# Ordering of the vector engine's running sums between consecutive weight sets in the projection stage

A Trainium2 kernel in raw Bass, reviewed for correctness before it was run.

## The reference

~~~python
import math
import jax, jax.numpy as jnp
from jax import lax
import numpy as np
D_MODEL = 1024
BATCH = 1
SEQ = 2048
DEPTH = 1
SSM_HEADS = 16
SSM_HEAD_DIM = 64
SSM_INNER = SSM_HEADS * SSM_HEAD_DIM
SSM_GROUPS = 4
SSM_HEADS_PER_GROUP = SSM_HEADS // SSM_GROUPS
SSM_STATE = 128
SSM_CONV = 4
SSM_CHUNK = 128
SSM_CONV_DIM = SSM_INNER + 2 * SSM_GROUPS * SSM_STATE
ATTN_HEAD_DIM = 64
ATTN_SLOTS = 8
ATTN_PATTERNS = ((128, 1), (512, 4), (2048, 16))
ATTN_GROUPS = len(ATTN_PATTERNS)
ATTN_Q_WIDTH = ATTN_GROUPS * ATTN_SLOTS * ATTN_HEAD_DIM
ATTN_KV_WIDTH = ATTN_SLOTS * ATTN_HEAD_DIM
ATTN_BLOCK = 128
SC_WIDTH = 512
SC_CONV = 3
N_BRANCH = 3
NORM_EPS = 1e-6
SPLITS = (
    SSM_INNER,
    SSM_CONV_DIM,
    SSM_HEADS,
    ATTN_Q_WIDTH,
    ATTN_KV_WIDTH,
    ATTN_KV_WIDTH,
    ATTN_KV_WIDTH,
    SC_WIDTH,
    SC_WIDTH,
    SC_WIDTH,
    SC_WIDTH,
    N_BRANCH * D_MODEL,
)
IN_WIDTH = sum(SPLITS)
SPLIT_OFFSETS = tuple(int(o) for o in np.cumsum(SPLITS)[:-1])
kernel_name = "hybrid_ssd_dilated_attn_shortconv"
def rms_norm(x, w):
    xf = x.astype(jnp.float32)
    y = xf * lax.rsqrt(jnp.mean(xf * xf, axis=-1, keepdims=True) + NORM_EPS)
    return (y * w.astype(jnp.float32)).astype(x.dtype)
def causal_depthwise_conv(x, w):
    k_width = w.shape[0]
    return lax.conv_general_dilated(
        x, w[:, None, :].astype(x.dtype), window_strides=(1,),
        padding=((k_width - 1, 0),), dimension_numbers=("NWC", "WIO", "NWC"),
        feature_group_count=x.shape[-1])
def ssd_scan(xdt, a, b_in, c_in):
    bsz, s = xdt.shape[:2]
    n_chunks = s // SSM_CHUNK
    def chunks(t):
        return jnp.moveaxis(t.reshape(bsz, n_chunks, SSM_CHUNK, *t.shape[2:]), 1, 0)
    causal = jnp.tril(jnp.ones((SSM_CHUNK, SSM_CHUNK), dtype=bool))[None, :, :, None, None]
    def step(state, inp):
        xc, ac, bc, cc = inp
        cs = jnp.cumsum(ac, axis=1)
        seg = cs[:, :, None] - cs[:, None, :]
        lmat = jnp.exp(jnp.where(causal, seg, -jnp.inf))
        cb = jnp.einsum("blgn,bsgn->blsg", cc, bc)
        y_diag = jnp.einsum("blsg,blsgj,bsgjp->blgjp", cb, lmat, xc)
        y_off = jnp.einsum("blgn,bgjpn,blgj->blgjp", cc, state, jnp.exp(cs))
        decay = jnp.exp(cs[:, -1:] - cs)
        new_state = (state * jnp.exp(cs[:, -1])[..., None, None]
                     + jnp.einsum("blgn,blgj,blgjp->bgjpn", bc, decay, xc))
        return new_state, y_diag + y_off
    state0 = jnp.zeros((bsz, SSM_GROUPS, SSM_HEADS_PER_GROUP, SSM_HEAD_DIM, SSM_STATE), jnp.float32)
    _, ys = lax.scan(step, state0, (chunks(xdt), chunks(a), chunks(b_in), chunks(c_in)))
    return jnp.moveaxis(ys, 0, 1).reshape(xdt.shape)
def ssd_branch(z, xbc, dt_raw, conv_w, conv_b, dt_bias, a_log, d_skip, norm_w):
    bsz, s, _ = xbc.shape
    xbc = jax.nn.silu(causal_depthwise_conv(xbc, conv_w) + conv_b.astype(xbc.dtype))
    gn = SSM_GROUPS * SSM_STATE
    xs = xbc[..., :SSM_INNER].astype(jnp.float32).reshape(
        bsz, s, SSM_GROUPS, SSM_HEADS_PER_GROUP, SSM_HEAD_DIM)
    b_in = xbc[..., SSM_INNER:SSM_INNER + gn].astype(jnp.float32).reshape(bsz, s, SSM_GROUPS, SSM_STATE)
    c_in = xbc[..., SSM_INNER + gn:].astype(jnp.float32).reshape(bsz, s, SSM_GROUPS, SSM_STATE)
    dt = jax.nn.softplus(dt_raw.astype(jnp.float32) + dt_bias.astype(jnp.float32))
    dt = dt.reshape(bsz, s, SSM_GROUPS, SSM_HEADS_PER_GROUP)
    a_neg = -jnp.exp(a_log.astype(jnp.float32)).reshape(SSM_GROUPS, SSM_HEADS_PER_GROUP)
    y = ssd_scan(xs * dt[..., None], dt * a_neg, b_in, c_in)
    y = y + xs * d_skip.astype(jnp.float32).reshape(SSM_GROUPS, SSM_HEADS_PER_GROUP, 1)
    yg = y.reshape(bsz, s, SSM_INNER) * jax.nn.silu(z.astype(jnp.float32))
    yg = yg.reshape(bsz, s, SSM_GROUPS, SSM_INNER // SSM_GROUPS)
    yg = yg * lax.rsqrt(jnp.mean(yg * yg, axis=-1, keepdims=True) + NORM_EPS)
    yg = yg.reshape(bsz, s, SSM_INNER) * norm_w.astype(jnp.float32)
    return yg.astype(z.dtype)
def dilated_window_attention(q, k, v, window, dilation):
    bsz, s, h, dh = q.shape
    n_back = window // dilation
    length = s // dilation
    n_blocks = -(-length // ATTN_BLOCK)
    padded = n_blocks * ATTN_BLOCK
    def residues(t):
        return t.reshape(bsz, length, dilation, h, dh).transpose(0, 2, 1, 3, 4)
    qr = jnp.pad(residues(q), ((0, 0), (0, 0), (0, padded - length), (0, 0), (0, 0)))
    qb = qr.reshape(bsz, dilation, n_blocks, ATTN_BLOCK, h, dh)
    def key_blocks(t):
        tr = jnp.pad(residues(t), ((0, 0), (0, 0), (ATTN_BLOCK, padded - length), (0, 0), (0, 0)))
        tr = tr.reshape(bsz, dilation, n_blocks + 1, ATTN_BLOCK, h, dh)
        return jnp.concatenate([tr[:, :, :-1], tr[:, :, 1:]], axis=3)
    kb = key_blocks(k)
    vb = key_blocks(v)
    q_idx = jnp.arange(ATTN_BLOCK)[:, None] + ATTN_BLOCK
    k_idx = jnp.arange(2 * ATTN_BLOCK)[None, :]
    diff = q_idx - k_idx
    band = (diff >= 0) & (diff <= n_back)
    key_pos = jnp.arange(n_blocks)[:, None] * ATTN_BLOCK - ATTN_BLOCK + k_idx
    valid = band[None] & (key_pos >= 0)[:, None, :]
    scores = jnp.einsum("brnqhd,brnkhd->brnhqk", qb, kb) * (ATTN_HEAD_DIM ** -0.5)
    scores = jnp.where(valid[None, None, :, None], scores, -jnp.inf)
    m = jnp.max(scores, axis=-1, keepdims=True)
    p = jnp.exp(scores - m)
    den = jnp.sum(p, axis=-1)
    o = jnp.einsum("brnhqk,brnkhd->brnqhd", p, vb) / jnp.moveaxis(den, -1, -2)[..., None]
    lse = jnp.moveaxis(m[..., 0] + jnp.log(den), -1, -2)
    o = o.reshape(bsz, dilation, padded, h, dh)[:, :, :length]
    o = o.transpose(0, 2, 1, 3, 4).reshape(bsz, s, h, dh)
    lse = lse.reshape(bsz, dilation, padded, h)[:, :, :length]
    lse = lse.transpose(0, 2, 1, 3).reshape(bsz, s, h)
    return o, lse
def attention_branch(q, k, v):
    bsz, s, _ = q.shape
    qf = q.astype(jnp.float32).reshape(bsz, s, ATTN_GROUPS, ATTN_SLOTS, ATTN_HEAD_DIM)
    kf = k.astype(jnp.float32).reshape(bsz, s, ATTN_SLOTS, ATTN_HEAD_DIM)
    vf = v.astype(jnp.float32).reshape(bsz, s, ATTN_SLOTS, ATTN_HEAD_DIM)
    outs, lses = [], []
    for g, (window, dilation) in enumerate(ATTN_PATTERNS):
        o, lse = dilated_window_attention(qf[:, :, g], kf, vf, window, dilation)
        outs.append(o)
        lses.append(lse)
    weights = jax.nn.softmax(jnp.stack(lses, axis=0), axis=0)
    out = jnp.sum(weights[..., None] * jnp.stack(outs, axis=0), axis=0)
    return out.reshape(bsz, s, ATTN_KV_WIDTH).astype(q.dtype)
def hybrid_layer(x, norm_pre, norm_post, w_in, ssm_conv_w, ssm_conv_b, dt_bias, a_log,
                 d_skip, ssm_norm, sc_conv_w, p_ssm, p_attn, p_sc, w_out):
    bsz, s, _ = x.shape
    h = rms_norm(x, norm_pre)
    proj = h @ w_in.astype(h.dtype)
    (z, xbc, dt_raw, q, k, v, g_attn, u, b_sc, c_sc, g_sc, merge) = jnp.split(
        proj, SPLIT_OFFSETS, axis=-1)
    y_ssm = ssd_branch(z, xbc, dt_raw, ssm_conv_w, ssm_conv_b, dt_bias, a_log, d_skip, ssm_norm)
    y_attn = attention_branch(q, k, v) * jax.nn.silu(g_attn)
    y_sc = b_sc * causal_depthwise_conv(c_sc * u, sc_conv_w) * jax.nn.silu(g_sc)
    gates = jax.nn.sigmoid(merge.astype(jnp.float32)).reshape(bsz, s, N_BRANCH, D_MODEL)
    merged = (gates[:, :, 0] * (y_ssm @ p_ssm.astype(y_ssm.dtype)).astype(jnp.float32)
              + gates[:, :, 1] * (y_attn @ p_attn.astype(y_attn.dtype)).astype(jnp.float32)
              + gates[:, :, 2] * (y_sc @ p_sc.astype(y_sc.dtype)).astype(jnp.float32))
    out = merged.astype(x.dtype) @ w_out.astype(x.dtype)
    return x + rms_norm(out, norm_post)
def setup_inputs(seed: int = 0) -> dict:
    key = jax.random.key(seed)
    ks = jax.random.split(key, 16)
    def nrm(k, shape, scale):
        return jax.random.normal(k, shape, jnp.float32) * scale
    x = nrm(ks[0], (BATCH, SEQ, D_MODEL), 1.0)
    norm_pre = 1.0 + nrm(ks[1], (DEPTH, D_MODEL), 0.05)
    norm_post = 1.0 + nrm(ks[2], (DEPTH, D_MODEL), 0.05)
    w_in = nrm(ks[3], (DEPTH, D_MODEL, IN_WIDTH), D_MODEL ** -0.5)
    ssm_conv_w = nrm(ks[4], (DEPTH, SSM_CONV, SSM_CONV_DIM), SSM_CONV ** -0.5)
    ssm_conv_b = nrm(ks[5], (DEPTH, SSM_CONV_DIM), 0.01)
    dt0 = jnp.exp(jax.random.uniform(ks[6], (DEPTH, SSM_HEADS), jnp.float32,
                                     math.log(1e-3), math.log(1e-1)))
    dt_bias = dt0 + jnp.log(-jnp.expm1(-dt0))
    a_log = jnp.log(jax.random.uniform(ks[7], (DEPTH, SSM_HEADS), jnp.float32, 1.0, 16.0))
    d_skip = 1.0 + nrm(ks[8], (DEPTH, SSM_HEADS), 0.05)
    ssm_norm = 1.0 + nrm(ks[9], (DEPTH, SSM_INNER), 0.05)
    sc_conv_w = nrm(ks[10], (DEPTH, SC_CONV, SC_WIDTH), SC_CONV ** -0.5)
    p_ssm = nrm(ks[11], (DEPTH, SSM_INNER, D_MODEL), SSM_INNER ** -0.5)
    p_attn = nrm(ks[12], (DEPTH, ATTN_KV_WIDTH, D_MODEL), ATTN_KV_WIDTH ** -0.5)
    p_sc = nrm(ks[13], (DEPTH, SC_WIDTH, D_MODEL), SC_WIDTH ** -0.5)
    w_out = nrm(ks[14], (DEPTH, D_MODEL, D_MODEL), D_MODEL ** -0.5)
    return {"x": x, "norm_pre": norm_pre, "norm_post": norm_post, "w_in": w_in,
            "ssm_conv_w": ssm_conv_w, "ssm_conv_b": ssm_conv_b, "dt_bias": dt_bias,
            "a_log": a_log, "d_skip": d_skip, "ssm_norm": ssm_norm, "sc_conv_w": sc_conv_w,
            "p_ssm": p_ssm, "p_attn": p_attn, "p_sc": p_sc, "w_out": w_out}
def reference(x, norm_pre, norm_post, w_in, ssm_conv_w, ssm_conv_b, dt_bias, a_log,
              d_skip, ssm_norm, sc_conv_w, p_ssm, p_attn, p_sc, w_out):
    for i in range(DEPTH):
        x = hybrid_layer(x, norm_pre[i], norm_post[i], w_in[i], ssm_conv_w[i], ssm_conv_b[i],
                         dt_bias[i], a_log[i], d_skip[i], ssm_norm[i], sc_conv_w[i],
                         p_ssm[i], p_attn[i], p_sc[i], w_out[i])
    return x
_drawn_inputs = setup_inputs
def setup_inputs(seed=0):
    import zlib
    import numpy as np
    out = dict(_drawn_inputs(seed))
    spreads = {}
    factors = {'ssm_conv_b': 6.037, 'd_skip': 9.164}
    for name, (base, spread) in spreads.items():
        noise = np.random.default_rng([zlib.crc32(name.encode()), seed]).standard_normal(out[name].shape)
        drawn = base * np.exp(spread * noise) if base else spread * noise
        out[name] = __import__('jax').numpy.asarray(drawn.astype(out[name].dtype))
    for name, factor in factors.items():
        out[name] = (out[name] * factor).astype(out[name].dtype)
    return out
~~~

## The kernel before

This version failed with a data race:

~~~text
RaceCondition: Single-core race (core 0)
WRITE(work) without proper synchronization with prior op READ(work) which is DVE instruction #169, but this WRITE is only synchronized with DVE instructions through #168.
Prior Instruction I-12791 : DVE TensorTensor wait:S[p_sums_r2]>=88 out=[dt.float32@p_stage_set+1024:[[4096, 128], [1, 512]]] in=[dt.float32@p_acc_set+512:[[4096, 128], [1, 512]], dt.float32@work_set+2568:[[4096, 128], [1, 512]]] op=AluOpType.add  update:S[p_sums_r2]++1
Current Instruction I-12794 : DVE TensorTensor wait:S[p_p1_r]>=14 out=[dt.float32@work_set+2568:[[4096, 128], [1, 512]]] in=[dt.float32@p_acc_set+1024:[[4096, 128], [1, 512]], dt.float32@work_set+2056:[[4096, 128], [1, 512]]] op=AluOpType.add  update:S[p_sums_r2]++1
~~~

Parts that the change does not touch are left out, as marked.

~~~python
import itertools
from contextlib import ExitStack
import concourse.bass as bass
from concourse import mybir
F32 = mybir.dt.float32
F32R = mybir.dt.float32r
ALU = mybir.AluOpType
ACT = mybir.ActivationFunctionType
P = 128
SEQ, DM = 2048, 1024
KC = DM // P
TILES = SEQ // P
BANK = 512
SPANS = SEQ // BANK
HEADS, HDIM, GROUPS, STATE = 16, 64, 4, 128
SSM = HEADS * HDIM
HALF = SEQ // 2
GW = SSM // GROUPS
SLOTS, PATTERNS = 8, ((128, 1), (512, 4), (2048, 16))
KV = SLOTS * HDIM
PAIR = 2 * HDIM
OUT_W = HDIM + 1
SC = 512
EPS = 1e-6
NEG = -1e30
C_Z = 0
C_XBC = C_Z + SSM
C_DT = C_XBC + SSM + 2 * GROUPS * STATE
C_Q = C_DT + HEADS
C_G = C_Q + 3 * KV + 2 * KV
C_U = C_G + KV
C_B, C_C, C_GSC = C_U + SC, C_U + 2 * SC, C_U + 3 * SC
C_MERGE = C_U + 4 * SC
IN_W = C_MERGE + 3 * DM
class Scope:
# ... lines 36 to 38 left out
    def sb(self, name, shape, dt=F32):
        return self.stack.enter_context(self.nc.sbuf_tensor(name, shape, dt))
    def ps(self, name, shape, dt=F32):
        return self.stack.enter_context(self.nc.psum_tensor(name, shape, dt))
    def sem(self, name):
        return self.stack.enter_context(self.nc.semaphore(name))
    def cleared_sem(self, name):
        self.cleared.append(self.nc.alloc_semaphore(name=name))
# ... lines 47 to 55 left out
PRODUCTS = SUMS = 7
FIRST_HALF = (("gates", 12), ("kv", 4), ("g", 2), ("q", 6), ("xbc", 8), ("sc", 8), ("z", 4))
SECOND_HALF = (("z", 4), ("q", 6), ("xbc", 8), ("sc", 8), ("kv", 4), ("g", 2))
SETS = [(kind, i, half) for half, kinds in enumerate((FIRST_HALF, SECOND_HALF)) for kind, n in kinds for i in range(n)]
NSETS = len(SETS)
TURN = sum(n for _, n in FIRST_HALF)
B11, B21, B12, B22 = range(4)
PAD = 4
# ... lines 64 to 87 left out
def projection_stage(nc, w, d, kept, wt, v, v_all, ident, eps):
    BPREP, TSTEP, DT, CHAIN = 1, 9, (41, 44), 46
    with ExitStack() as stack:
# ... lines 91 to 134 left out
        sums_made, first_hi, hi_made, w_made, prod = (
            cleared("p_" + n) for n in ("sums_r", "first_hi", "hi_r", "w_made", "prod"))
        p1_made, mixed_in = cleared("p_p1_r"), cleared("p_sums_r2")
        stored = cleared_sems("p_stored", 4)
        posted, post_made, step = cleared("p_posted"), cleared("p_post_r"), cleared("p_step")
# ... lines 140 to 167 left out
        with nc.Block() as block:
            @block.sync
            def _(sp):
# ... lines 171 to 175 left out
                def store_set(u):
# ... lines 177 to 197 left out
                    else:
                        for m in range(2):
                            if kind in ("gates", "kv"):
                                sp.wait_ge(mixed_in, SUMS * u + 6 + m)
                            else:
                                sp.wait_ge(posted, before(u, posted_by_act) + m + 1)
# ... lines 204 to 356 left out
            def _(pe):
# ... lines 358 to 381 left out
                for u in range(NSETS):
                    half = SETS[u][2]
                    for k in range(PRODUCTS):
# ... lines 385 to 388 left out
                        if k == 0 and u:
                            pe.wait_ge(mixed_in, SUMS * u - 2)
                        if k == 1 and u:
                            pe.wait_ge(mixed_in, SUMS * u - 1)
                        if k == 3 and u:
                            pe.wait_ge(mixed_in, SUMS * u)
                        if k == 4:
                            pe.wait_ge(p1_made, u + 1)
                        if k == 5:
                            pe.wait_ge(mixed_in, SUMS * u + 1)
                        if k == 6:
                            pe.wait_ge(mixed_in, SUMS * u + 4)
                        for c in range(4):
                            hi, lo = (x[:, k, c * P:(c + 1) * P] for x in (w_hi, w_lo))
# ... lines 403 to 433 left out
            def _(act):
# ... lines 435 to 467 left out
                def product_one(u):
                    act.wait_ge(prod, PRODUCTS * u + 1)
                    if u:
                        act.wait_ge(mixed_in, SUMS * u - 2)
                    act.activation(p1 if u else p1_first, acc[:, X], ACT.Copy).then_inc(p1_made, 1)
                def split_weight(u, k):
# ... lines 474 to 479 left out
                def finish(u, m):
                    kind, i, half = SETS[u]
                    if kind in ("z", "g"):
                        at = stage[:, u % 2 * 2 + m]
                        act.wait_ge(mixed_in, SUMS * u + 6 + m)
                        act.activation(at, at, ACT.Silu).then_inc(posted, 1)
                    elif kind == "q":
                        r = PATTERNS[(2 * i + m) // 4][1]
                        act.wait_ge(mixed_in, SUMS * u + 6 + m)
                        wait_stage(act, u, m)
                        act.activation(stage[:, m].bitcast(F32R).rearrange("p (r m) -> p r m", r=r),
# ... lines 491 to 495 left out
                    elif kind == "sc" and i % 2 and m == 0:
                        act.wait_ge(mixed_in, SUMS * u + 7)
                        act.activation(body[1], body[1], ACT.Silu).then_inc(posted, 1)
                def split_loaded(k):
                    act.wait_ge(op_loaded[k], 16)
                    act.activation(op_flat(k, 0), op_flat(k, 1).bitcast(F32), ACT.Copy).then_inc(op_hi[k], 1)
                for u in range(NSETS):
                    late = u and SETS[u - 1][0] == "xbc"
                    product_one(u)
                    for k in range(PRODUCTS):
                        if u + 1 < NSETS:
                            split_weight(u + 1, k)
                        if k == 0:
                            if BPREP <= u < BPREP + 8:
                                j = u - BPREP
                                square(8 + j, (bx_loaded, 16 * (j + 1)), work[:, :DM], conv[1])
                            if u == 0:
                                act.wait_ge(t_made, 3)
                                split_op(3, b_raw[B12])
                                act.wait_ge(t_made, 4)
                                split_op(6, b_raw[B21])
                        if u and k == (2 if late else 0):
                            finish(u - 1, 0)
                        if u and k == (4 if late else 0):
                            finish(u - 1, 1)
                        if u == TURN - 1 and k >= 2:
                            split_loaded(k - 2)
                        if u == TURN and k < 2:
                            split_loaded(k + 5)
                        if k == 0 and u - 1 in DT:
                            half = SETS[u][2]
                            act.wait_ge(dt_prod, half + 1)
                            act.wait_ge(post_made, before(u, posted_by_dve))
                            if half:
                                act.wait_ge(dt_turned, 1)
                            act.activation(dt_rows.rearrange("p (b n) -> p b n", b=2), acc[:2 * HEADS, CV:CV + 2], ACT.Copy
                                           ).then_inc(dt_taken, 1)
                        if u == CHAIN and k == 1:
                            act.wait_ge(chain_dve, 1)
                            act.activation(t1, t1, ACT.Exp, scale=-1.0).then_inc(chain_act, 1)
                            act.wait_ge(consts_loaded, 16 * 11)
                            act.activation(alog_b[:], alog_b[:], ACT.Exp).then_inc(chain_act, 1)
                        if u == CHAIN and k == 6:
                            act.wait_ge(chain_dve, 2)
                            act.activation(t3, t2, ACT.Ln).then_inc(chain_act, 1)
                        if u == CHAIN + 1 and k == 4:
                            act.wait_ge(cs_prod, 1)
                            act.activation(v["ecs"], ps_cs, ACT.Exp).then_inc(chain_act, 1)
                            act.activation(v["elast"], ps_last, ACT.Exp).then_inc(chain_act, 1)
                        if u == CHAIN + 1 and k == 6:
                            act.wait_ge(chain_dve, 10)
                            act.activation(t1, t0, ACT.Exp).then_inc(chain_act, 1)
                act.wait_ge(unit_loaded, 32)
                act.wait_ge(prod, PRODUCTS * NSETS - 1)
                act.activation(w_hi[:].rearrange("p k n -> p (k n)")[:, 2 * DM:3 * DM], raw[1].rearrange("p c n -> p (c n)"),
                               ACT.Copy).then_inc(unit_hi, 1)
                act.wait_ge(b12_loaded, 16)
                act.activation(op_flat(3, 0), op_flat(3, 1).bitcast(F32), ACT.Copy).then_inc(b12_hi, 1)
                for m in range(2):
                    finish(NSETS - 1, m)
            @block.vector
            def _(dve):
                tt, ts, stt = dve.tensor_tensor, dve.tensor_scalar, dve.scalar_tensor_tensor
                steps = itertools.count(1)
                def scale(n, x):
                    at = slice(n, n + 1)
                    dve.wait_ge(std_made, n + 1)
                    dve.reciprocal(rstd[:, at], std[:, at]).then_inc(rstd_made, 1)
                    dve.wait_ge(rstd_made, n + 1)
                    ts(x, x, rstd[:, at], None, ALU.mult).then_inc(scaled, 1)
                def evacuate(group):
                    dve.wait_ge(turned, group + 1)
                    for c in range(1, KC, 2):
                        ts(blocks_of[group][:, c * BANK:(c + 1) * BANK], acc[:, c], w_pre[:, c:c + 1], None, ALU.mult
                           ).then_inc(ev_dve, 1)
                def lo_of(k, of, use):
                    dve.wait_ge(op_hi[k], use)
                    tt(op_flat(k, 1), of, op_flat(k, 0).bitcast(F32), ALU.subtract).then_inc(op_ready[k], 1)
                def lo_loaded(k):
                    lo_of(k, op_flat(k, 1).bitcast(F32), 2)
                for n in range(4):
                    scale(n, x_tile(n))
                dve.wait_ge(pre_loaded, 16)
                evacuate(0)
                for n in range(4, 8):
                    scale(n, x_tile(n))
                lo_of(0, b_raw[B11], 1)
                evacuate(1)
                dve.wait_ge(ev_act, 8)
                dve.wait_ge(ev_dve, 8)
                dve.wait_ge(op_ready[0], 1)
                tt(b_raw[B11], b_raw[B12], b_raw[B11], ALU.subtract).then_inc(t_made, 1)
                dve.wait_ge(t_made, 1)
                tt(t2_raw, b_raw[B22], b_raw[B11], ALU.subtract).then_inc(t_made, 1)
                lo_of(1, t2_raw, 1)
                lo_of(2, b_raw[B11], 1)
                tt(b_raw[B12], b_raw[B12], b_raw[B22], ALU.subtract).then_inc(t_made, 1)
                lo_of(3, b_raw[B12], 1)
                dve.wait_ge(op_ready[4], 1)
                dve.wait_ge(t_made, 2)
                tt(b_raw[B21], b_raw[B21], t2_raw, ALU.subtract).then_inc(t_made, 1)
                def convolve(u, m, taps):
                    kind, i, half = SETS[u]
                    b = 2 * i + m
                    if taps[0] == 3:
                        if (kind, i) == ("xbc", 0):
                            dve.wait_ge(halo_made, 2)
                            dve.wait_ge(consts_loaded, 16 * 11)
                        else:
                            dve.wait_ge(posted, before(u - 1, posted_by_act) + m + 1)
                        dve.tensor_copy(pre[m][:, 1:PAD], halo[:, b, :3]).then_inc(step, 1)
                        dve.wait_ge(step, next(steps))
                        dve.wait_ge(mixed_in, SUMS * u + 6 + m)
                        if half == 0:
                            dve.tensor_copy(halo[:, b, :3], pre[m][:, HALF + 1:HALF + PAD])
                        ts(conv[m], body[m], cw[:, b, 3:4], cb[:, b:b + 1], ALU.mult, ALU.add).then_inc(step, 1)
                    for tap in taps:
                        if tap < 3:
                            dve.wait_ge(step, next(steps))
                            stt(conv[m], pre[m][:, tap + 1:tap + 1 + HALF], cw[:, b, tap:tap + 1], conv[m], ALU.mult, ALU.add
                                ).then_inc(step if tap else post_made, 1)
                def finish(u):
                    kind, i, half = SETS[u]
                    done = before(u, posted_by_dve)
                    if kind == "q":
                        for m in range(2):
                            r = PATTERNS[(2 * i + m) // 4][1]
                            dve.wait_ge(posted, before(u, posted_by_act) + m + 1)
                            wait_stage(dve, u, 2 + m)
                            tt(stage[:, 2 + m].bitcast(F32R).rearrange("p (r m) -> p r m", r=r),
                               body[m].rearrange("p (m r) -> p r m", r=r), stage[:, m].rearrange("p (r m) -> p r m", r=r),
                               ALU.subtract).then_inc(post_made, 1)
                    elif kind == "xbc":
                        convolve(u, 0, (1, 0))
                        convolve(u, 1, (3, 2, 1, 0))
                    elif kind == "sc" and i % 2 == 0:
                        f = i // 2
                        tap = lambda t: scw[:, f, t:t + 1]
                        dve.wait_ge(mixed_in, SUMS * u + 7)
                        tt(body[0], body[0], body[1], ALU.mult).then_inc(post_made, 1)
                        dve.tensor_copy(pre[0][:, 2:PAD], halo_sc[:, f]).then_inc(step, 1)
                        dve.wait_ge(step, next(steps))
                        dve.wait_ge(post_made, done + 1)
                        if half == 0:
                            dve.tensor_copy(halo_sc[:, f], pre[0][:, HALF + 2:HALF + PAD])
                        if f == 0:
                            dve.wait_ge(posted, before(u, posted_by_act))
                        ts(conv[0], body[0], tap(2), None, ALU.mult).then_inc(step, 1)
                        for back in (1, 2):
                            dve.wait_ge(step, next(steps))
                            stt(conv[0], pre[0][:, PAD - back:PAD - back + HALF], tap(2 - back), conv[0], ALU.mult, ALU.add
                                ).then_inc(step if back == 1 else post_made, 1)
                    elif kind == "sc":
                        dve.wait_ge(mixed_in, SUMS * u + 6)
                        dve.wait_ge(post_made, done)
                        tt(body[0], conv[0], body[0], ALU.mult).then_inc(post_made, 1)
                        dve.wait_ge(posted, before(u, posted_by_act) + 1)
                        dve.wait_ge(post_made, done + 1)
                        wait_stage(dve, u, u % 2 * 2)
                        tt(stage[:, u % 2 * 2], body[0], body[1], ALU.mult).then_inc(post_made, 1)
                for u in range(NSETS):
                    kind, i, half = SETS[u]
                    t_now, u_now = (t_sum, u_sum) if u else (t_first, u_first)
                    if u == TURN:
                        lo_loaded(3)
                        lo_loaded(4)
                    if u:
                        finish(u - 1)
                    if BPREP <= u < BPREP + 8:
                        scale(8 + u - BPREP, work[:, :DM])
                    if TSTEP <= u < TSTEP + 4:
                        c = u - TSTEP
                        part = lambda b: work[:, b * BANK:(b + 1) * BANK]
                        dve.wait_ge(tb_loaded, 16 * (c + 1))
                        tt(part(B11), part(B12), part(B11), ALU.subtract).then_inc(tb_made, 1)
                        tt(part(B12), part(B12), part(B22), ALU.subtract).then_inc(tb_made, 1)
                        dve.wait_ge(tb_made, 4 * c + 2)
                        tt(part(B22), part(B22), part(B11), ALU.subtract).then_inc(tb_made, 1)
                        dve.wait_ge(tb_made, 4 * c + 3)
                        tt(part(B21), part(B21), part(B22), ALU.subtract).then_inc(tb_made, 1)
                    if u == CHAIN:
                        dve.wait_ge(dt_made, 4)
                        stt(t1, t0, -1.0, t0, ALU.mult, ALU.max).then_inc(chain_dve, 1)
                    if u == CHAIN + 1:
                        dve.wait_ge(chain_act, 3)
                        ts(t2, t2, -1.0, None, ALU.add).then_inc(chain_dve, 1)
                        dve.wait_ge(chain_dve, 3)
                        ts(v["dt"], t2, 0.0, None, ALU.is_equal).then_inc(chain_dve, 1)
                        dve.wait_ge(chain_dve, 4)
                        tt(t3, t3, v["dt"], ALU.add)
                        tt(t2, t2, v["dt"], ALU.add).then_inc(chain_dve, 1)
                        dve.wait_ge(chain_dve, 5)
                        dve.reciprocal(t2, t2)
                        tt(t3, t3, t1, ALU.mult).then_inc(chain_dve, 1)
                        dve.wait_ge(chain_dve, 6)
                        tt(t3, t3, t2, ALU.mult).then_inc(chain_dve, 1)
                        dve.wait_ge(chain_dve, 7)
                        stt(v["dt"], t0, 0.0, t3, ALU.max, ALU.add).then_inc(step, 1)
                        dve.wait_ge(step, next(steps))
                        stt(v["a"].rearrange("p (c h) -> p c h", h=HEADS), v["dt"].rearrange("p (c h) -> p c h", h=HEADS), -1.0,
                            alog_b[:].unsqueeze(1).to_broadcast([P, TILES, HEADS]), ALU.mult, ALU.mult).then_inc(chain_dve, 1)
                    if u == CHAIN + 2:
                        dve.wait_ge(chain_act, 6)
                        tt(v["wdec"], v["dt"], t1, ALU.mult).then_inc(chain_dve, 1)
                    dve.wait_ge(prod, PRODUCTS * u + 2)
                    dve.wait_ge(p1_made, u + 1)
                    tt(t_now, acc[:, R0], p1 if u else p1_first, ALU.add).then_inc(mixed_in, 1)
                    if u == TURN:
                        lo_loaded(5)
                    dve.wait_ge(prod, PRODUCTS * u + 3)
                    dve.wait_ge(mixed_in, SUMS * u + 1)
                    tt(u_now, acc[:, R1], t_now, ALU.add).then_inc(mixed_in, 1)
                    if u == 0:
                        lo_of(6, b_raw[B21], 1)
                    if u == TURN:
                        lo_loaded(6)
                    if u == CHAIN + 2:
                        dve.wait_ge(cs_turned, 1)
                        dve.tensor_copy(tail, ps_dt).then_inc(cs_taken, 1)
                    dve.wait_ge(prod, PRODUCTS * u + 4)
                    dve.wait_ge(mixed_in, SUMS * u + 2)
                    if not padded(kind):
                        wait_stage(dve, u, u % 2 * 2 + 1)
                    elif u == TSTEP + 9:
                        dve.wait_ge(tb_stored, 16 * 4)
                    tt(out_block(u, 1, 1), acc[:, W], u_now, ALU.add).then_inc(mixed_in, 1)
                    tt(t_now, acc[:, W], t_now, ALU.add).then_inc(mixed_in, 1)
                    if u == TURN - 1:
                        lo_loaded(0)
                        lo_loaded(1)
                    if u == 2:
                        dve.wait_ge(dt_loaded, 16)
                        tt(dt_sum[:], dt_raw[:, :4], dt_raw[:, 4:], ALU.add).then_inc(dtw_made, 1)
                        dve.tensor_copy(dt_w[:, :KC, :HEADS], dt_raw[:]).then_inc(dtw_made, 1)
                        dve.wait_ge(dtw_made, 1)
                        dve.tensor_copy(dt_w[:, KC:, :HEADS], dt_sum[:])
                        dve.wait_ge(dtw_made, 2)
                        tt(dt_w[:, :KC, HEADS:], dt_raw[:], dt_w[:, :KC, :HEADS].bitcast(F32), ALU.subtract
                           ).then_inc(dtw_made, 1)
                        dve.wait_ge(dtw_made, 3)
                        tt(dt_w[:, KC:, HEADS:], dt_sum[:], dt_w[:, KC:, :HEADS].bitcast(F32), ALU.subtract
                           ).then_inc(dtw_made, 1)
                    if BPREP <= u < BPREP + 8:
                        j = u - BPREP
                        dve.wait_ge(turned, 3 + j)
                        if j:
                            dve.wait_ge(h_stored, 32 * j)
                        tt(work[:, DM:2 * DM].rearrange("p (c t) -> p c t", c=KC), conv[0].rearrange("p (c t) -> p c t", c=KC),
                           w_pre[:].unsqueeze(2).to_broadcast([P, KC, P]), ALU.mult).then_inc(h_made, 1)
                    if u - 1 in DT:
                        dve.wait_ge(dt_turned, half + 1)
                        if half == 0:
                            dve.wait_ge(consts_loaded, 16 * 11)
                        rows = t0[:, half * TILES // 2 * HEADS:(half + 1) * TILES // 2 * HEADS].rearrange(
                            "p (c h) -> p c h", h=HEADS)
                        both = ps_dt.rearrange("p (c a h) -> p a c h", a=2, h=HEADS)
                        tt(rows, both[:, 0], bias_b[:].unsqueeze(1).to_broadcast([P, TILES // 2, HEADS]), ALU.add
                           ).then_inc(dt_made, 1)
                        dve.wait_ge(dt_made, 2 * half + 1)
                        tt(rows, both[:, 1], rows, ALU.add).then_inc(dt_made, 1)
                    if u == CHAIN:
                        dve.wait_ge(chain_act, 1)
                        ts(t2, t1, 1.0, None, ALU.add).then_inc(chain_dve, 1)
                    dve.wait_ge(prod, PRODUCTS * u + 5)
                    if not padded(kind):
                        wait_stage(dve, u, u % 2 * 2)
                    tt(out_block(u, 0, 0), acc[:, X], p1 if u else p1_first, ALU.add).then_inc(mixed_in, 1)
                    dve.wait_ge(prod, PRODUCTS * u + 6)
                    tt(out_block(u, 0, 1), acc[:, R0], u_now, ALU.add).then_inc(mixed_in, 1)
                    if u == TURN - 1:
                        lo_loaded(2)
                    if kind == "xbc":
                        convolve(u, 0, (3, 2))
                    if u == CHAIN + 1:
                        dve.wait_ge(cs_prod, 1)
                        dve.tensor_copy(v["cs"], ps_cs).then_inc(chain_dve, 1)
                        dve.wait_ge(chain_dve, 9)
                        tt(t0, ps_last, v["cs"], ALU.subtract).then_inc(chain_dve, 1)
                    dve.wait_ge(prod, PRODUCTS * u + 7)
                    dve.wait_ge(mixed_in, SUMS * u + 4)
                    tt(out_block(u, 1, 0), acc[:, W], t_now, ALU.add).then_inc(mixed_in, 1)
                finish(NSETS - 1)
                dve.wait_ge(b12_hi, 1)
                tt(op_flat(3, 1), op_flat(3, 1).bitcast(F32), op_flat(3, 0).bitcast(F32), ALU.subtract).then_inc(b12_made, 1)
                dve.wait_ge(b12_made, 1)
        s.clear()
def ssd_gates_stage(nc, w, d, h, wt, v, ident, eps):
    PAIRS, UNITS, ITEMS = TILES // 2, 3 * DM // P, 6
    raw = wt["raw"]
    w_hi, w_lo = (wt[n][:].rearrange("p k n -> p (k n)")[:, :3 * DM].rearrange("p (s c n) -> p s c n", s=3, c=KC)
                  for n in ("w_hi", "w_lo"))
    dt, cs, ecs, elast, wdec, tri, dskip = (v[n] for n in ("dt", "cs", "ecs", "elast", "wdec", "tri", "dskip"))
    with ExitStack() as stack:
        s = Scope(nc, stack)
        xbc_t = wt["work"][:].rearrange("p k (b t) -> p k b t", t=P)
        z_t = s.sb("s_zt", [P, 2, KC, P])
        x_tok, xdec, xd, sdec, state, yg, y, sq, yn = (
            s.sb("s_" + n, [P, SSM]) for n in ("xtok", "xdec", "xd", "sdec", "state", "yg", "y", "sq", "yn"))
        norm_b = s.sb("s_norm", [P, SSM])
        b_tok = s.sb("s_btok", [P, GROUPS * STATE])
        sums = s.sb("s_sums", [P, HEADS, P])
        xdt = s.sb("s_xdt", [P, SSM + HDIM])
        cbm = s.sb("s_cbm", [P, GROUPS, P])
        fall = s.sb("s_fall", [P, 2, 4, P])
        mix = s.sb("s_mix", [P, 2, 4, P])
        ss, std, rstd = (s.sb(n, [P, GROUPS]) for n in ("s_ss", "s_std", "s_rstd"))
        y_out = s.sb("s_yout", [P, KC, P])
        g_out = s.sb("s_gout", [P, 2, BANK])
        ps_x = s.ps("s_psx", [P, SSM])
        ps_m = s.ps("s_psm", [P, SSM])
        ps_y = s.ps("s_psy", [P, 2, 2, GW])
        acc = s.ps("s_acc", [P, BANK])
        loaded, z_loaded, norm_loaded = s.sems("s_loaded", 2), s.sems("s_z_loaded", 2), s.sem("s_norm_loaded")
        x_transposed, b_transposed, cb_ready, z_transposed = (
            s.sem(n) for n in ("s_xT", "s_bT", "s_cb", "s_zT"))
        x_tok_ready, b_tok_ready, cbm_ready, yo_ready, skip_added, sdec_ready = (
            s.sem(n) for n in ("s_xtok_r", "s_btok_r", "s_cbm_r", "s_yo_r", "s_skip_r", "s_sdec_r"))
        sums_loaded, xdt_ready, xdec_ready, squared, std_made, rstd_made, yn_made, out_made = (
            s.sem(n) for n in ("s_sums_loaded", "s_xdt_r", "s_xdec_r", "s_sq_r", "s_std_r", "s_rstd_r", "s_yn_r",
                               "s_out_r"))
        stored, carried = s.sem("s_stored"), s.sem("s_carried")
        raw_loaded, w_hi_made, g_stored = s.sem("s_raw_loaded"), s.sem("s_whi_r"), s.sems("s_g_stored", 2)
        y_made = s.sem("s_y_made")
        decay_made = s.sem("s_decay_made")
        fall_made = s.sem("s_fall_made")
        mix_made = s.sem("s_mix_made")
        y_taken = s.sem("s_y_taken")
        update_made = s.sem("s_update_made")
        gated = s.sem("s_gated")
        xd_made = s.sem("s_xd_made")
        out_taken = s.sem("s_out_taken")
        state_made = s.sem("s_state_made")
        w_made = s.sem("s_w_made")
        item_made = s.sem("s_item_made")
        item_taken = s.sem("s_item_taken")
        def heads(ap):
            return ap.rearrange("p (h q) -> p h q", q=HDIM)
        def spread(ap, n, width=HDIM):
            return ap.unsqueeze(2).to_broadcast([P, n, width])
        with nc.Block() as block:
            @block.sync
            def _(sp):
                def load_chunk(c, k, first=False):
                    at = bass.ds(c * P, P)
                    if not first:
                        sp.dma_start(xbc_t[:, k], d["xbc"][:, :, at].rearrange("b p t -> p b t")).then_inc(loaded[k], 16)
                    sp.dma_start(z_t[:, k], d["z"][:, :, at].rearrange("b p t -> p b t")).then_inc(z_loaded[k], 16)
                def load_sums(c):
                    sp.dma_start(sums[:].rearrange("p h l -> p (h l)"), d["cs"][bass.ds(c, 1)].rearrange(
                        "o h l -> o (h l)").to_broadcast([P, HEADS * P])).then_inc(sums_loaded, 16)
                def load_unit(u):
                    sp.wait_ge(w_made, u)
                    sp.dma_start(raw[:, 0], w["w_in"][0, :, bass.ds(C_MERGE + P * u, P)].rearrange(
                        "(c p) n -> p c n", p=P)).then_inc(raw_loaded, 16)
                def store_item(i, j):
                    sp.wait_ge(item_taken, ITEMS * i + j + 2)
                    sp.dma_start(d["gates"][bass.ds(3 * i + j // 2, 1), :, HALF + j % 2 * BANK:HALF + (j % 2 + 1) * BANK
                                            ].rearrange("o p t -> p (o t)"), g_out[:, j % 2]
                                 ).then_inc(g_stored[j % 2], 16)
                def chunks(i, last):
                    for k in range(2):
                        c = 2 * i + k
                        if not (last and k):
                            sp.wait_ge(y_made, 4 * c + 8)
                            load_chunk(c + 1, 1 - k)
                            load_unit(3 * i + 2 + k)
                        store_item(i, 3 * k)
                        store_item(i, 3 * k + 1)
                        if not (last and k):
                            sp.wait_ge(fall_made, 4 * c + 4)
                            load_sums(c + 1)
                        if k and not last:
                            load_unit(3 * i + 4)
                        store_item(i, 3 * k + 2)
                        sp.wait_ge(out_taken, c + 2)
                        sp.dma_start(d["y_ssm"][:, :, bass.ds(c * P, P)].rearrange("b p t -> p b t"), y_out[:]
                                     ).then_inc(stored, 16)
                load_sums(0)
                load_chunk(0, 0, first=True)
                sp.dma_start(norm_b[:], w["ssm_norm"][0:1, :].to_broadcast([P, SSM])).then_inc(norm_loaded, 16)
                with sp.Fori(0, PAIRS - 1) as i:
                    chunks(i, False)
                chunks(PAIRS - 1, True)
                sp.wait_ge(stored, 16 * TILES + 16)
                for j in range(2):
                    sp.wait_ge(g_stored[j], 16 * UNITS + 16)
            @block.gpsimd
            def _(pool):
                def split(u, slot):
                    pool.wait_ge(raw_loaded, 16 * u - 16)
                    wait_alone(pool, item_made, 2 * u, carried)
                    pool.tensor_copy(w_hi[:, slot], raw[:, 0]).then_inc(w_hi_made, 1)
                    pool.wait_ge(w_hi_made, u)
                    pool.tensor_tensor(w_lo[:, slot], raw[:, 0], w_hi[:, slot], ALU.subtract).then_inc(w_made, 1)
                def chunks(i, last):
                    for k in range(2):
                        c = 2 * i + k
                        at = bass.ds(c * HEADS, HEADS)
                        wait_alone(pool, x_tok_ready, c + 1, carried)
                        pool.tensor_tensor(heads(xdt[:, :SSM]), heads(x_tok[:]), spread(dt[:, at], HEADS), ALU.mult
                                           ).then_inc(xdt_ready, 1)
                        wait_alone(pool, state_made, c + 1, carried)
                        pool.tensor_tensor(heads(sdec[:]), heads(state[:]), spread(elast[:, at], HEADS), ALU.mult
                                           ).then_inc(sdec_ready, 1)
                        wait_alone(pool, update_made, c + 1, carried)
                        pool.tensor_tensor(heads(xdec[:]), heads(x_tok[:]), spread(wdec[:, at], HEADS), ALU.mult
                                           ).then_inc(xdec_ready, 1)
# ... lines 903 to 1100 left out
def attention_stage(nc, w, d, ident, raw, y_lo):
    NB, PAIRS = TILES, SLOTS // 2
# ... lines 1103 to 1105 left out
    NS, NV = len(steps), 12
    SPAN = NB // 2
    TURNS = (NS + NV) // 2
    FIRST = NV // 3
# ... lines 1110 to 1389 left out
BRANCHES = [("y_ssm", "p_ssm", 0, 8), ("y_sc", "p_sc", 8, 4), ("y_attn", "p_attn", 12, 4)]
def merge_branches_stage(nc, w, d, ident, raw, y_lo_of_ssd):
    NM, UNITS, LATE, FULL, SECOND = DM // P, 20, 4, 8, 12
# ... lines 1393 to 1880 left out
def build(nc, w, out):
    def scratch(name, shape):
        return nc.dram_tensor(name, shape, F32, kind="Internal").ap()
# ... lines 1884 to 1915 left out
INS = ("x", "norm_pre", "norm_post", "w_in", "ssm_conv_w", "ssm_conv_b", "dt_bias", "a_log", "d_skip", "ssm_norm",
       "sc_conv_w", "p_ssm", "p_attn", "p_sc", "w_out")
def kernel(**inputs):
# ... lines 1919 to 1923 left out
    w = {name: nc.dram_tensor(name, a.shape, F32, kind="ExternalInput").ap() for name, a in arrays.items()}
    out = nc.dram_tensor("out", (1, SEQ, DM), F32, kind="ExternalOutput").ap()
# ... lines 1926 to 1928 left out
~~~

## The change

The projection stage computes each 256-channel by 1024-token set with seven Winograd products. The vector engine folds these into four output blocks through two running sums, `t_sum` and `u_sum`, which every set reuses. The change makes the first sum of a set wait until all seven sums of the previous set have completed. The new `t_sum` is then written only after the last reader of the old one, and the reported race between sets 12 and 13 goes away.

~~~diff
--- before.py
+++ after.py
@@ -698,8 +698,10 @@
                         dve.wait_ge(chain_act, 6)
                         tt(v["wdec"], v["dt"], t1, ALU.mult).then_inc(chain_dve, 1)
                     dve.wait_ge(prod, PRODUCTS * u + 2)
                     dve.wait_ge(p1_made, u + 1)
+                    if u:
+                        dve.wait_ge(mixed_in, SUMS * u)
                     tt(t_now, acc[:, R0], p1 if u else p1_first, ALU.add).then_inc(mixed_in, 1)
                     if u == TURN:
                         lo_loaded(5)
                     dve.wait_ge(prod, PRODUCTS * u + 3)
~~~

## The check

The check is the build for the chip, then a run in the instruction-level simulator with its race detector on. The run must end, and the outputs must be finite and agree with the reference within bounds. The ways it can end:

A. it passes
B. a data race: two accesses to the same memory (SBUF, PSUM or DRAM) that nothing orders, a PSUM bank conflict among them
C. a semaphore race: a wait that different increments can meet, or an increment or clear that is not ordered with a wait and can change what the wait sees
D. deadlock or hang: instructions wait on each other for ever, whether the build finds the cycle, the simulator stops, or the run times out
E. NaN or inf turns up in an output or on the way
F. wrong values: finite, but they differ from the reference by more than the check allows
G. a read of memory that was never written or still holds another tile's data, or an access out of bounds
H. the build refuses the kernel: no space, an operand or instruction that the hardware rules do not allow, or a check of the builder such as low-precision accumulation
I. the chip stops the program with an error

## The review, before the run

**The reported hazard.** The earlier reader waits for 88 = 7·12+4, so it is the last sum of set 12, `tt(out_block(u, 1, 0), acc[:, W], t_now, ALU.add)`. The writer waits for `p1_made` ≥ 14, so it is the first sum of set 13. Sets 1–8 wait on `rstd_made` and sets 9–12 on `tb_made`, both incremented by DVE. Set 13 is the first with neither, and `finish(12)` does nothing for `kv`.

The new wait is `mixed_in` ≥ 7·13 = 91. Each set increments `mixed_in` seven times: t, u, out11, t, out00, out01, out10. The 91st increment is therefore exactly that reader.

**Deadlock and semaphores.** DVE alone increments `mixed_in`, in queue order, and every awaited increment precedes the wait in its own queue. The wait always completes, and no other engine can satisfy it early. Set 0 skips it and uses `t_first`.

**Other running-sum hazards.**
- Sum 2 waits 7u+1, so `u_sum` is written after all its readers in set u−1.
- Sums 3 and 4 wait 7u+2. That covers the read of `u_now` and the in-place update of `t_now` after sum 2 read it.
- Sum 7 waits 7u+4, after that update.
- `p1` is rewritten by ACT after 7u−2, which is sum 5 of set u−1, its last reader.

**PSUM banks.**
- X: k=0 waits 7u−2 and k=4 waits `p1_made`.
- R0: k=1 waits 7u−1 (old sum 6) and k=5 waits 7u+1.
- R1: k=2 follows sum 2 of the previous set, covered by 7u−2.
- W: k=3 waits 7u (old sum 7) and k=6 waits 7u+4, after both readers.

No product lands in a bank that is still being read.

**Output buffers after set 13.**
- Stage slots: `wait_stage` precedes the first write of slot m=1 (sum 3) and of slot m=0 (sum 5). Stores of gates and kv wait 7u+6+m, which matches m=0 complete at sum 6 and m=1 at sum 7.
- Padded sets: set 18 waits for `tb_stored` 64 before its first body write.
- DVE reads of `pre` and `body` in `finish(u-1)` precede sum 1 in the queue. Sum 2's wait on sum 1 therefore orders them before the body writes.
- ACT's reads of `body` for q and its in-place Silu for sc are covered by DVE's `posted` waits inside `finish`.
- `conv` is guarded by `posted` for xbc and for the first sc set.
- `step` balances: four increments and four waits per xbc block, three and three per sc block, one and one in the dt chain.

**Turnover and dt chain.** At sets 43–44, `lo_loaded` for operands 0, 1 and 2 comes after sums 4 and 6 of set 43, before the products that need them. Operands 3–6 follow in set 44 ahead of k=3 to k=6. `chain_dve` counts 1 to 11 and `chain_act` 1 to 6 without a cycle in the visible code. The new wait adds no edge to another engine.

**Numerics.** The sums match Winograd's identities: U2=P1+P6, U4=U2+P5, C22=U4+P7, U3=U2+P7. The sign changes are folded into the B operands. The change alters no arithmetic.

**Least trusted.** The detector stopped inside set 13, so 62 later sets and the stages behind them were not reached in that run. `wait_stage`, parts of ACT's `finish`, the GpSimd block and most stores are not visible. In set 47, ACT and DVE both read `ps_cs` after `cs_prod` with no order between them. These are two reads, so an ordinary data-race rule does not object. The PSUM page of the Trainium skill does count concurrent reads of one bank by two engines as a collision on hardware. A second, unrelated race is the main remaining risk.

A 0.76, B 0.13, C 0.02, D 0.02, E 0.01, F 0.03, G 0.01, H 0.01, I 0.01

Forecast: A.

## The result

The version failed with a data race.

~~~text
PsumBankConflict: PSUM bank conflict (core 0): DVE READ(p_acc) and the earlier Activation READ(p_acc) both use PSUM bank 7, partitions 0-31, and nothing orders them: the earlier instruction is Activation instruction #493 and engine DVE is only synchronized with Activation instructions through #484. Two engines may not access one 2048-byte PSUM bank within the same 32-partition quadrant at the same time, reads included and whether or not their bytes overlap (here partitions 0-127 on Activation and 0-127 on DVE): the bank is one single-ported RAM per partition and the hardware does not arbitrate. On trn2 the NEFF runs to completion and NRT reports TRAINIUM_NC_ERROR_TYPE_PSUM_COLLISION (NRT_EXEC_COMPLETED_WITH_ERR, code 1004), a colliding read can return corrupted data and a colliding Activation or DVE write is mostly dropped; measured for every pairing of a PE write, an Activation read or write and a DVE read or write in one block, clean across quadrants and across banks. Order the two with a semaphore wait, or put them on different banks. (neuron-cc's scheduler fences such pairs, in a pass concourse does not run; Tile serializes the accesses to each PSUM bank.)
Prior Instruction I-11623 : ACT Activation out=[dt.float32@v_all_set+1024:[[1536, 128], [1, 256]]] in=[dt.float32@p_acc_set+3840:[[4096, 128], [1, 256]], 0, 1, 0] func=ActivationFunctionType.Exp  update:S[p_chain_act]++1
Current Instruction I-13805 : DVE TensorCopy wait:S[p_cs_prod]>=1 out=[dt.float32@v_all_set+512:[[1536, 128], [1, 256]]] in=[dt.float32@p_acc_set+3584:[[4096, 128], [1, 256]]]  update:S[p_chain_dve]++1
~~~

## The repair

A later version passed the same check. Against the failing version:

~~~diff
--- before.py
+++ after.py
@@ -763,19 +763,19 @@
                         wait_stage(dve, u, u % 2 * 2)
                     tt(out_block(u, 0, 0), acc[:, X], p1 if u else p1_first, ALU.add).then_inc(mixed_in, 1)
                     dve.wait_ge(prod, PRODUCTS * u + 6)
                     tt(out_block(u, 0, 1), acc[:, R0], u_now, ALU.add).then_inc(mixed_in, 1)
                     if u == TURN - 1:
                         lo_loaded(2)
                     if kind == "xbc":
                         convolve(u, 0, (3, 2))
                     if u == CHAIN + 1:
-                        dve.wait_ge(cs_prod, 1)
+                        dve.wait_ge(chain_act, 5)
                         dve.tensor_copy(v["cs"], ps_cs).then_inc(chain_dve, 1)
                         dve.wait_ge(chain_dve, 9)
                         tt(t0, ps_last, v["cs"], ALU.subtract).then_inc(chain_dve, 1)
                     dve.wait_ge(prod, PRODUCTS * u + 7)
                     dve.wait_ge(mixed_in, SUMS * u + 4)
                     tt(out_block(u, 1, 0), acc[:, W], t_now, ALU.add).then_inc(mixed_in, 1)
                 finish(NSETS - 1)
                 dve.wait_ge(b12_hi, 1)
                 tt(op_flat(3, 1), op_flat(3, 1).bitcast(F32), op_flat(3, 0).bitcast(F32), ALU.subtract).then_inc(b12_made, 1)
~~~

## Why

**Fault.** Two engines read one PSUM bank in set 47 (`CHAIN + 1`), and neither waits for the other. ScalarE runs at `if u == CHAIN + 1 and k == 4:`:

- `act.wait_ge(cs_prod, 1)`
- `act.activation(v["ecs"], ps_cs, ACT.Exp).then_inc(chain_act, 1)`
- `act.activation(v["elast"], ps_last, ACT.Exp).then_inc(chain_act, 1)`

VectorE runs, after its sixth sum of the same set:

- `dve.wait_ge(cs_prod, 1)`
- `dve.tensor_copy(v["cs"], ps_cs).then_inc(chain_dve, 1)`

At these lines both engines wait only for `cs_prod`, by its name the matmul result; its increment is not printed. `cs_prod` orders each behind TensorE and says nothing about the order between the two.

**The message.** The prior instruction is the `elast` Exp, reading 256 floats at `p_acc_set+3840`. The current one is the `cs` copy, reading 256 floats at `p_acc_set+3584`. A bank holds 512 floats, and 3584 = 7·512, so the two tensors are the halves of bank 7. Their bytes are disjoint. The rule goes by bank and 32-partition quadrant, reads included, so that does not help.

VectorE is "only synchronized with Activation instructions through #484", and the Exp is #493. VectorE's last visible wait on ScalarE before the copy is `dve.wait_ge(p1_made, u + 1)`, met by `product_one(47)`. After that, ScalarE's queue holds five `split_weight(48, k)` calls for k = 0 to 4, two Silu instructions of `finish(46, m)` (set 46 is a `z` set), and the two Exps. If each `split_weight` call is one instruction (its body is not printed), that is nine, and 493 − 9 = 484.

The `ecs` Exp, just before #493 in ScalarE's queue, is unordered with the copy in the same way. The tool names only the later one.

**What the change did.** The added `dve.wait_ge(mixed_in, SUMS * u)` has nothing to do with this conflict. It ordered the reader and writer of the earlier report: in set 13 it waits for 91, which is the last sum of set 12. That race is not reported again, and the run reached set 47. The conflicting lines are the same in both versions. The earlier run stopped on the race in set 13 before reaching them.

**Repair.** One line differs: the copy now waits with `dve.wait_ge(chain_act, 5)`. `chain_act` counts as follows:

- Set 46: the Exp of `t1` (1), the Exp of `alog_b` (2), the Ln (3).
- Set 47: `ecs` (4), `elast` (5), and the Exp of `t0` (6).

Five therefore means that both Exps that read bank 7 have completed. The matmul is still covered, because ScalarE's Exps themselves wait for `cs_prod`. The next VectorE read of the bank, `tt(t0, ps_last, v["cs"], ALU.subtract)`, follows the copy through `chain_dve` 9, so it is ordered as well.

The new wait closes no cycle. ScalarE places the two Exps before its own `act.wait_ge(chain_dve, 10)` at `k == 6`, and VectorE makes 9 with the copy itself and 10 after it.

This is a cure: the reads are now serialised in fact. The later version passed with this line alone. Placing `ps_cs` and `ps_last` in different banks would not be enough alone, since both engines also read `ps_cs` itself (not run).

**Not settled.** The message says that nothing orders the two reads. It does not say whether they overlapped in simulated time.

## On a chip

Yes, if the two reads overlap in time: the PSUM page of the Trainium skill reports that ScalarE reads against VectorE reads of one bank and quadrant raised `PSUM_COLLISION` on every execute, disjoint columns included, ended with status 1004 and mostly returned wrong data. Here that could corrupt `cs`, `ecs` or `elast`. No chip run is shown, so whether this kernel's timing makes them overlap is open.

## The review in hindsight

The review found the place and chose the wrong letter. It wrote: "In set 47, ACT and DVE both read `ps_cs` after `cs_prod` with no order between them." That is the missing order; the tool named the neighbouring pair, the Exp that reads `ps_last` in the same bank. The step that went wrong follows it: "These are two reads, so an ordinary data-race rule does not object." The forecast leaned on that rule, as if the detector applied no other to two reads. Letter B counts PSUM bank conflicts, and the next sentence of the review itself cited reads colliding on hardware.

With the missing order stated in the review's own words and a rule that forbids it, this was a finding, yet it was filed as a remaining risk with B at 0.13.

The PSUM section had the same gap. It closed with "No product lands in a bank that is still being read.", which tests TensorE writes against readers and never ScalarE reads against VectorE reads.

The analysis of the added wait was right: 91 is exactly the reader in the report, and that race did not return.

## What to carry to other kernels

For every PSUM bank, list the accesses of all engines, reads included, and look for a wait between each pair on different engines. Two consumers that wait on the same producer semaphore are not ordered with each other by that wait, and disjoint columns of one bank in the same 32-partition quadrant do not save them. When a change removes the race at which a detector stopped, treat the code after that point as not yet checked, and weigh any unordered pair found there as a likely next failure.
